# A change to a kernel

A Trainium2 kernel in Tile for eight cores. Each change is traced through the code before it is run; then its result is given, and at the end why.

## The reference

~~~python
import math
import jax, jax.numpy as jnp
from jax import lax
import numpy as np
D_MODEL = 1024
BATCH = 1
SEQ = 1024
DEPTH = 2
N_MIXERS = 2
EXPAND = 2
E = EXPAND * D_MODEL
A_HEADS = 4
A_DH = E // A_HEADS
A_CONV = 4
QKV_BLOCK = 4
CHUNK = 64
B_CONV = 3
PLE_DIM = 256
N_A = (DEPTH + 1) // 2
N_B = DEPTH // 2
ALPHA = (2.0 * DEPTH) ** 0.25
BETA = (8.0 * DEPTH) ** -0.25
LN_EPS = 1e-5
GN_EPS = 1e-6
kernel_name = "hybrid_mlstm_shortconv_deepnorm"
def _layer_norm(x, g, b):
    xf = x.astype(jnp.float32)
    mu = jnp.mean(xf, axis=-1, keepdims=True)
    var = jnp.mean(jnp.square(xf - mu), axis=-1, keepdims=True)
    y = (xf - mu) * lax.rsqrt(var + LN_EPS) * g.astype(jnp.float32) + b.astype(jnp.float32)
    return y.astype(x.dtype)
def _causal_dwconv(u, w):
    K = w.shape[0]
    return lax.conv_general_dilated(
        u, w[:, None, :].astype(u.dtype), window_strides=(1,), padding=[(K - 1, 0)],
        dimension_numbers=("NWC", "WIO", "NWC"), feature_group_count=u.shape[-1])
def _blockdiag(u, w):
    g, blk, _ = w.shape
    ub = u.reshape(u.shape[:-1] + (g, blk))
    return jnp.einsum("bsgi,gio->bsgo", ub, w.astype(u.dtype)).reshape(u.shape)
def _mlstm_cell(q, k, v, i_pre, f_pre):
    Bsz, S, _ = q.shape
    nc = S // CHUNK
    def heads(t):
        return t.astype(jnp.float32).reshape(Bsz, nc, CHUNK, A_HEADS, A_DH).transpose(1, 0, 3, 2, 4)
    def gates(t):
        return t.astype(jnp.float32).reshape(Bsz, nc, CHUNK, A_HEADS).transpose(1, 0, 3, 2)
    qh = heads(q)
    kh = heads(k) * (A_DH ** -0.5)
    vh = heads(v)
    ig = gates(i_pre)
    lf = jax.nn.log_sigmoid(gates(f_pre))
    causal = jnp.tril(jnp.ones((CHUNK, CHUNK), dtype=bool))
    def body(carry, xs):
        C, n, m = carry
        qc, kc, vc, igc, lfc = xs
        a = jnp.cumsum(lfc, axis=-1)
        Dm = a[..., :, None] - a[..., None, :] + igc[..., None, :]
        Dm = jnp.where(causal, Dm, -jnp.inf)
        g = a + m[..., None]
        mj = jnp.maximum(g, jnp.max(Dm, axis=-1))
        sc = jnp.einsum("bhjd,bhsd->bhjs", qc, kc) * jnp.exp(Dm - mj[..., None])
        inter = jnp.exp(g - mj)
        num = jnp.einsum("bhjs,bhsd->bhjd", sc, vc) \
            + inter[..., None] * jnp.einsum("bhjk,bhvk->bhjv", qc, C)
        den = jnp.sum(sc, axis=-1) + inter * jnp.einsum("bhjk,bhk->bhj", qc, n)
        h = num / jnp.maximum(jnp.abs(den), jnp.exp(-mj))[..., None]
        aL = a[..., -1]
        ws = aL[..., None] - a + igc
        m_new = jnp.maximum(aL + m, jnp.max(ws, axis=-1))
        decay = jnp.exp(ws - m_new[..., None])
        carry_scale = jnp.exp(aL + m - m_new)
        C_new = carry_scale[..., None, None] * C + jnp.einsum("bhsv,bhsk->bhvk", vc * decay[..., None], kc)
        n_new = carry_scale[..., None] * n + jnp.einsum("bhs,bhsk->bhk", decay, kc)
        return (C_new, n_new, m_new), h
    init = (jnp.zeros((Bsz, A_HEADS, A_DH, A_DH), jnp.float32),
            jnp.zeros((Bsz, A_HEADS, A_DH), jnp.float32),
            jnp.zeros((Bsz, A_HEADS), jnp.float32))
    _, hs = lax.scan(body, init, (qh, kh, vh, ig, lf))
    return hs.transpose(1, 0, 3, 2, 4).reshape(Bsz, S, A_HEADS, A_DH)
def _mlstm_branch(x, w_in, conv_w, conv_b, w_q, w_k, w_v, b_i, b_f, gn_w, skip, w_out):
    Bsz, S, _ = x.shape
    proj = x @ w_in.astype(x.dtype)
    xm, o_pre, z, gts = jnp.split(proj, [E, 2 * E, 3 * E], axis=-1)
    i_pre = gts[..., :A_HEADS] + b_i.astype(x.dtype)
    f_pre = gts[..., A_HEADS:] + b_f.astype(x.dtype)
    xc = jax.nn.silu(_causal_dwconv(xm, conv_w) + conv_b.astype(x.dtype))
    q = _blockdiag(xc, w_q)
    k = _blockdiag(xc, w_k)
    v = _blockdiag(xm, w_v)
    h = _mlstm_cell(q, k, v, i_pre, f_pre)
    mu = jnp.mean(h, axis=-1, keepdims=True)
    var = jnp.mean(jnp.square(h - mu), axis=-1, keepdims=True)
    hn = ((h - mu) * lax.rsqrt(var + GN_EPS)).reshape(Bsz, S, E) * gn_w.astype(jnp.float32)
    y = (jax.nn.sigmoid(o_pre.astype(jnp.float32)) * hn
         + skip.astype(jnp.float32) * xc.astype(jnp.float32)) * jax.nn.silu(z.astype(jnp.float32))
    return y.astype(x.dtype) @ w_out.astype(x.dtype)
def _shortconv_branch(x, w_in, conv_w, w_out):
    proj = x @ w_in.astype(x.dtype)
    bg, cg, hx, z = jnp.split(proj, 4, axis=-1)
    u = _causal_dwconv(cg * hx, conv_w)
    y = jax.nn.silu(z) * bg * u
    return y @ w_out.astype(x.dtype)
def setup_float32(seed: int = 0) -> dict:
    key = jax.random.key(0)
    ks = jax.random.split(key, 24)
    nrm = jax.random.normal
    f32 = jnp.float32
    return {
        "x": nrm(ks[0], (BATCH, SEQ, D_MODEL), f32),
        "p": nrm(ks[1], (DEPTH, BATCH, SEQ, PLE_DIM), f32),
        "a_w_in": nrm(ks[2], (N_A, D_MODEL, 3 * E + 2 * A_HEADS), f32) * D_MODEL ** -0.5,
        "a_conv_w": nrm(ks[3], (N_A, A_CONV, E), f32) * A_CONV ** -0.5,
        "a_conv_b": 0.01 * nrm(ks[4], (N_A, E), f32),
        "a_w_q": nrm(ks[5], (N_A, E // QKV_BLOCK, QKV_BLOCK, QKV_BLOCK), f32) * QKV_BLOCK ** -0.5,
        "a_w_k": nrm(ks[6], (N_A, E // QKV_BLOCK, QKV_BLOCK, QKV_BLOCK), f32) * QKV_BLOCK ** -0.5,
        "a_w_v": nrm(ks[7], (N_A, E // QKV_BLOCK, QKV_BLOCK, QKV_BLOCK), f32) * QKV_BLOCK ** -0.5,
        "a_b_i": 0.1 * nrm(ks[8], (N_A, A_HEADS), f32),
        "a_b_f": jnp.linspace(3.0, 6.0, A_HEADS, dtype=f32)[None, :] + 0.1 * nrm(ks[9], (N_A, A_HEADS), f32),
        "a_gn_w": 1.0 + 0.02 * nrm(ks[10], (N_A, E), f32),
        "a_skip": 1.0 + 0.02 * nrm(ks[11], (N_A, E), f32),
        "a_w_out": nrm(ks[12], (N_A, E, D_MODEL), f32) * (E ** -0.5) * BETA,
        "b_w_in": nrm(ks[13], (N_B, D_MODEL, 4 * E), f32) * D_MODEL ** -0.5,
        "b_conv_w": nrm(ks[14], (N_B, B_CONV, E), f32) * B_CONV ** -0.5,
        "b_w_out": nrm(ks[15], (N_B, E, D_MODEL), f32) * (E ** -0.5) * BETA,
        "ln_g": 1.0 + 0.02 * nrm(ks[16], (DEPTH, D_MODEL), f32),
        "ln_b": 0.02 * nrm(ks[17], (DEPTH, D_MODEL), f32),
        "ple_w": nrm(ks[18], (DEPTH, PLE_DIM, D_MODEL), f32) * PLE_DIM ** -0.5,
        "ple_gate_w": nrm(ks[19], (DEPTH, D_MODEL, D_MODEL), f32) * D_MODEL ** -0.5,
    }
def reference_float32(x, p, a_w_in, a_conv_w, a_conv_b, a_w_q, a_w_k, a_w_v, a_b_i, a_b_f, a_gn_w,
              a_skip, a_w_out, b_w_in, b_conv_w, b_w_out, ln_g, ln_b, ple_w, ple_gate_w):
    for i in range(DEPTH):
        j = i // N_MIXERS
        if i % N_MIXERS == 0:
            y = _mlstm_branch(x, a_w_in[j], a_conv_w[j], a_conv_b[j], a_w_q[j], a_w_k[j], a_w_v[j],
                              a_b_i[j], a_b_f[j], a_gn_w[j], a_skip[j], a_w_out[j])
        else:
            y = _shortconv_branch(x, b_w_in[j], b_conv_w[j], b_w_out[j])
        x = _layer_norm(ALPHA * x + y, ln_g[i], ln_b[i])
        gate = jax.nn.sigmoid(x @ ple_gate_w[i].astype(x.dtype))
        x = x + gate * (p[i].astype(x.dtype) @ ple_w[i].astype(x.dtype))
    return x
_drawn_inputs = setup_float32
def setup_float32(seed=0):
    import zlib
    import numpy as np
    out = dict(_drawn_inputs(seed))
    spreads = {}
    factors = {'a_conv_b': 8.0, 'a_b_i': 64.0, 'a_gn_w': 47.093, 'a_skip': 43.168}
    for name, (base, spread) in spreads.items():
        noise = np.random.default_rng([zlib.crc32(name.encode()), seed]).standard_normal(out[name].shape)
        drawn = base * np.exp(spread * noise) if base else spread * noise
        out[name] = __import__('jax').numpy.asarray(drawn.astype(out[name].dtype))
    for name, factor in factors.items():
        out[name] = (out[name] * factor).astype(out[name].dtype)
    return out
def setup_inputs():
    return {k: jnp.asarray(v).astype(jnp.bfloat16) for k, v in setup_float32(0).items()}
def reference(**inputs):
    out = reference_float32(**{k: v.astype(jnp.float32) for k, v in inputs.items()})
    return jax.tree.map(lambda v: v.astype(jnp.bfloat16), out)
~~~

## The kernel

This version passes the check below. Parts that the changes do not touch are left out, as marked.

~~~python
import contextlib
from concourse import bass, mybir
from concourse.kernels.custom_comms.operand import DstId, remote_transfer
from concourse.libnrt import (
    PhysicalAddress,
    get_dma_mask_from_physical,
    logical_to_physical_core_id,
)
from concourse.masks import make_identity
BF = mybir.dt.bfloat16
F32 = mybir.dt.float32
ALU = mybir.AluOpType
ACT = mybir.ActivationFunctionType
ALPHA = 4.0 ** 0.25
LN_EPS = 1e-5
GN_EPS = 1e-6
PAD = 4
def input_shard_spec():
    return {}
def kernel(tc, ins, outs):
    nc = tc.nc
    SP = nc.sync
    P = 128
    x_in, p_in = ins["x"][0], ins["p"]
    a_w = ins["a_w_in"][0].rearrange("(k p) n -> p k n", p=P)
    b_w = ins["b_w_in"][0].rearrange("(k p) n -> p k n", p=P)
    out = outs[0]
    spid = nc.sync.partition_id()
    vpid = nc.vector.partition_id()
    vpar = vpid % 2
    with contextlib.ExitStack() as st:
        W = st.enter_context(tc.tile_pool(name="W", bufs=1, side="left"))
        PS = st.enter_context(tc.tile_pool(name="PS", bufs=8, space=bass.MemoryType.PSUM))
        def bank(name):
            return PS.tile([P, 512], F32, name=name, tag="bank")
        def bank16(name):
            return PS.tile([P, 1024], BF, name=name, tag="bank")
        st.enter_context(tc.manual_schedule())
        vpid2 = (vpid // 2) * 2 + 1 - vpid % 2
        V_, S_, G_ = nc.vector, nc.scalar, nc.gpsimd
        mm = nc.tensor.matmul
        yall = W.tile([P, 2, 4, 4, 64], BF, name="yall")
        halo = W.tile([P, 12, 64], BF, name="halo")
        XO = 2 * (PAD + 1024)
        rx = W.tile([P, XO + 2048 + 4096], BF, name="rx")
        xm_o = rx[:, 0:XO].rearrange("p (c t) -> p c t", c=2)
        xc_o = rx[:, XO : XO + 2048].rearrange("p (c t) -> p c t", c=2)
        xT1 = rx[:, XO + 2048 : XO + 6144].rearrange("p (b k t) -> p b k t", b=8, k=8)
        ident = W.tile([P, P], BF, name="ident")
        identf = W.tile([P, P], F32, name="identf")
        rows = W.tile([P, P], BF, name="rows")
        rows2 = W.tile([P, P], BF, name="rows2")
        pen2 = W.tile([P, 2, 64], F32, name="pen2")
        vec2 = W.tile([P, P], F32, name="vec2")
        vall = W.tile([P, 7, 16], F32, name="vall")
        wsel = W.tile([P, 3, 4, 4], BF, name="wsel")
        wraw = W.tile([P, 3, 4, 4], BF, name="wraw")
        gb = W.tile([P, 2], BF, name="gb")
        pn = W.tile([P, 2, 256], BF, name="pn")
        epst = W.tile([P, 1], F32, name="epst")
        onesf = W.tile([P, P], F32, name="onesf")
        ones = W.tile([P, P], BF, name="ones")
        o512 = W.tile([P, P], BF, name="o512")
        o1024 = W.tile([P, P], BF, name="o1024")
        tri = W.tile([P, P], F32, name="tri")
        bdm = W.tile([P, 32, 4], BF, name="bdm")
        vecs = W.tile([P, 7, 4], F32, name="vecs")
        gnh = W.tile([P, 4], F32, name="gnh")
        lng2 = W.tile([P, 2, 8, 64], BF, name="lng2")
        lnb2 = W.tile([P, 2, 8, 64], BF, name="lnb2")
        xoT = W.tile([P, 8, P], BF, name="xoT")
        pTt = W.tile([P, 2, 2, P], BF, name="pTt")
        pleA = W.tile([P, 8, P], BF, name="pleA")
        pleB = W.tile([P, 8, P], BF, name="pleB")
        w_pl = W.tile([P, 2, 2, 1024], BF, name="w_pl")
        w_outA = W.tile([P, 16, 1024], BF, name="w_outA", tag="wo", bufs=1)
        w_gA = W.tile([P, 8, 1024], BF, name="w_gA", tag="wg", bufs=1)
        stX = contextlib.ExitStack()
        stL = contextlib.ExitStack()
        stE = contextlib.ExitStack()
        E = stE.enter_context(tc.tile_pool(name="E", bufs=1, side="right"))
        xT = E.tile([P, 8, 512], BF, name="xT")
        xown = E.tile([P, 8, 64], BF, name="xown")
        xTo = E.tile([P, 8, 8, 64], BF, name="xTo")
        w_xm = E.tile([P, 8, 256], BF, name="w_xm")
        w_g = E.tile([P, 8, 2], BF, name="w_g")
        w_o = E.tile([P, 8, 512], BF, name="w_o")
        w_z = E.tile([P, 8, 512], BF, name="w_z")
        Xp = stX.enter_context(tc.tile_pool(name="Xp", bufs=1, side="right"))
        xn = Xp.tile([P, 4, 1024], BF, name="xn")
        xn1 = Xp.tile([64, 1024], BF, name="xn1")
        nc.vector.memset(rows[:], 0.0)
        spid2 = (spid // 2) * 2 + 1 - spid % 2
        sh = spid // 2
        xr = x_in.rearrange("(b p) d -> p b d", p=P)
        for b in range(2):
            SP.dma_start(out=xn[:, b, :], in_=xr[:, b, :])
        SP.dma_start(out=xn1[:], in_=x_in[bass.ds(spid * 64 + 512, 64), :])
        SP.dma_start(out=xn[:, 2:4, :], in_=xr[:, 2:4, :])
        SP.dma_start(out=w_xm[:], in_=a_w[:, :, bass.ds(spid * 256, 256)])
        flatv = lambda nm: ins[nm].rearrange("u (c p) -> (u c) p", p=P)
        SP.dma_start(out=rows[0:64, :], in_=ins["a_conv_w"][0].rearrange("t (c p) -> (t c) p", p=P))
        SP.dma_start(out=rows[64:80, :], in_=flatv("a_conv_b"))
        SP.dma_start(out=rows[80:96, :], in_=flatv("a_gn_w"))
        SP.dma_start(out=rows[96:112, :], in_=flatv("a_skip"))
        SP.dma_start(out=w_g[:, :, 0:1], in_=a_w[:, :, bass.ds(sh + 6144, 1)])
        SP.dma_start(out=w_g[:, :, 1:2], in_=a_w[:, :, bass.ds(sh + 6148, 1)])
        AQ = nc.gpsimd
        gpid = nc.gpsimd.partition_id()
        gpar = gpid % 2
        V_.memset(ones[:], 1.0)
        pw = bank("warm")
        def warm_pe(n):
            for i in range(n):
                mm(pw[:, 0:P], lhsT=ones[:], rhs=ones[:], start=True, stop=True)
        warm_pe(20)
        make_identity(nc, ident[:])
        cc = st.enter_context(tc.collective(
            replica_groups=[list(range(8))], shared_outs=[rx[:], yall[:], halo[:]], sems=14))
        s_x, s_xm, s_xc, s_y0, s_y1, s_h, *s_f = cc.sems
        for j, nm in ((0, "a_w_q"), (1, "a_w_k"), (2, "a_w_v")):
            src = ins[nm][0].rearrange("(c g) i o -> (g i) c o", g=32)
            AQ.dma_start(out=wraw[:, j], in_=src[:, bass.ds((gpid // 2) * 4, 4), :])
        AQ.dma_start(out=gb[:, 0:1], in_=ins["a_b_i"][0, bass.ds(gpid // 2, 1)].partition_broadcast(P))
        AQ.dma_start(out=gb[:, 1:2], in_=ins["a_b_f"][0, bass.ds(gpid // 2, 1)].partition_broadcast(P))
        def transposes(b):
            pt = bank16("pt")
            for k in range(8):
                nc.tensor.transpose(pt[:, k * P : (k + 1) * P], xn[:, b, k * P : (k + 1) * P], ident[:])
            dst = xT[:, :, b * P : (b + 1) * P]
            src = pt[:].rearrange("p (k t) -> p k t", k=8)
            if b % 2:
                S_.copy(dst, src)
            else:
                V_.tensor_copy(dst, src)
        transposes(0)
        transposes(1)
        pt = bank16("pt1")
        for k in range(8):
            nc.tensor.transpose(pt[:, k * 64 : (k + 1) * 64], xn1[:, k * P : (k + 1) * P], ident[0:64, 0:64])
        V_.tensor_copy(xown[:], pt[:, 0:512].rearrange("p (k t) -> p k t", k=8))
        inc_x = cc.remote_dma_broadcast_einops(rx[:, XO + 2048 : XO + 6144].rearrange("p (b f) -> p b f", b=8),
                                               xown[:].rearrange("p k t -> p (k t)"),
                                               remote_sem=s_x, repeat="R p f -> S p R f")
        G_.memset(w_z[0:1, 0, 0:1], 0.0)
        for w_t, base in ((w_z, 4096), (w_o, 2048)):
            SP.dma_start(out=w_t[:, :, 0:256], in_=a_w[:, :, bass.ds(spid * 256 + base, 256)])
            SP.dma_start(out=w_t[:, :, 256:512], in_=a_w[:, :, bass.ds(spid2 * 256 + base, 256)])
        V_.memset(bdm[:], 1.0)
        V_.memset(epst[:], LN_EPS)
        V_.memset(onesf[:], 1.0)
        V_.memset(o512[:], 1.0 / 512)
        V_.memset(o1024[:], 1.0 / 1024)
        V_.memset(halo[:, 8:12, :], 0.0)
        V_.memset(rows2[:], 0.0)
        V_.memset(pen2[:], 0.0)
        G_.affine_select(out=tri[:], in_=onesf[:], pattern=[[1, P]], compare_op=ALU.is_ge,
                         fill=0.0, base=0, channel_multiplier=-1)
        make_identity(nc, identf[:])
        G_.affine_select(out=bdm[:], in_=bdm[:], pattern=[[-4, 32], [0, 4]], compare_op=ALU.is_ge,
                         fill=0.0, base=0, channel_multiplier=1)
        G_.affine_select(out=bdm[:], in_=bdm[:], pattern=[[4, 32], [0, 4]], compare_op=ALU.is_ge,
                         fill=0.0, base=3, channel_multiplier=-1)
        G_.affine_select(out=pen2[:], in_=pen2[:], pattern=[[64, 2], [1, 64]], compare_op=ALU.is_ge,
                         fill=1e30, base=0, channel_multiplier=-1)
        gblk = (2 * (gpid % 4) + gpid // 4, 8 + 2 * (gpid % 4) + 1 - gpid // 4)
        for v in range(2):
            AQ.dma_start(out=pn[64 * v : 64 * v + 64],
                         in_=p_in[:, 0, bass.ds(gblk[v] * 64, 64), :].rearrange("l t d -> t l d"))
        AQ.dma_start(out=rows2[0:16, :], in_=flatv("ln_g"))
        AQ.dma_start(out=rows2[16:32, :], in_=flatv("ln_b"))
# ... lines 172 to 174 left out
        wob = ins["b_w_out"][0].rearrange("(k p) n -> p k n", p=P)
        SP.dma_start(out=w_pl[:], in_=ins["ple_w"].rearrange("l (k p) n -> p l k n", p=P))
        L = stL.enter_context(tc.tile_pool(name="L1", bufs=1, side="left"))
        xm = L.tile([P, 2, PAD + 1024], BF, name="xm")
        xc = L.tile([P, 2, 1024], BF, name="xc")
        V_.memset(xm[:, :, 0:PAD], 0.0)
        def proj_xm(th, cs=range(2)):
            for c in cs:
                pp = bank("pxm")
                for k in range(8):
                    mm(pp[:], lhsT=w_xm[:, k, c * P : (c + 1) * P], rhs=x_th(th, k),
                       start=k == 0, stop=k == 7)
                S_.copy(xm[:, c, PAD + th * 512 : PAD + (th + 1) * 512], pp[:])
        par_view = lambda t: t.rearrange("p k (m u r) -> p k m u r", u=2, r=64)
        x_th = lambda th, k: xT1[:, :, k, :] if th else xT[:, k, :]
        def own_x(th):
            src = xT1.rearrange("p (m u) k r -> p k m u r", u=2) if th else par_view(xT[:])
            G_.tensor_copy(xTo[:, :, 4 * th : 4 * th + 4, :], src[:, :, :, bass.ds(gpar, 1), :])
        warm_pe(8)
        for b in range(2, 4):
            transposes(b)
        warm_pe(14)
        proj_xm(0)
        own_x(0)
        pt = bank16("ptv")
        nc.tensor.transpose(pt[:, 0:P], rows[:], ident[:])
        V_.tensor_copy(vall[:].rearrange("p a c -> p (a c)"), pt[:, 0:112])
        V_.tensor_copy(vecs[:, :, 0:2], vall[:, :, bass.ds(vpid * 2, 2)])
        V_.tensor_copy(vecs[:, :, 2:4], vall[:, :, bass.ds(vpid2 * 2, 2)])
        cw = lambda c, t: vecs[:, t, c : c + 1]
        cb = lambda c: vecs[:, 4, c : c + 1]
        skp = lambda c: vecs[:, 6, c : c + 1]
        bcw = lambda t, c: vec2[:, 32 + 16 * t + c : 33 + 16 * t + c]
        def conv(th, c):
            tag, nb = ("f32a", 2) if th == 0 else (("f32b", 1), ("f32c", 1))[c]
            acc = L.tile([P, 512], F32, name="acc", tag=tag, bufs=nb)
            for t in (3, 2, 1, 0):
                o = PAD - 3 + t + th * 512
                if t == 3:
                    V_.tensor_scalar_mul(acc[:], xm[:, c, o : o + 512], cw(c, t))
                else:
                    V_.scalar_tensor_tensor(out=acc[:], in0=xm[:, c, o : o + 512], scalar=cw(c, t),
                                            in1=acc[:], op0=ALU.mult, op1=ALU.add)
            return acc
        def silu_xc(th, c, acc):
            S_.activation(xc[:, c, th * 512 : (th + 1) * 512], acc[:], ACT.Silu, bias=cb(c))
        stX.close()
        L = stL.enter_context(tc.tile_pool(name="L", bufs=1, side="left", reuse_waits="tile"))
        cc.wait_inc(s_x, inc_x, acquire=[rx[:, XO + 2048 : XO + 6144]])
        own_x(1)
        wqT = L.tile([P, 4, P], BF, name="wqT")
        wkT = L.tile([P, 4, P], BF, name="wkT")
        wvB = L.tile([P, 4, P], BF, name="wvB")
        Mq = L.tile([P, 4, P], BF, name="Mq")
        G_.tensor_copy(wsel[:, :, 0:2, :], wraw[:, :, bass.ds(gpar * 2, 2), :])
        G_.tensor_copy(wsel[:, :, 2:4, :], wraw[:, :, bass.ds(2 - gpar * 2, 2), :])
        bds = [wvB] + [L.tile([P, 4, P], BF, name="bd", bufs=2) for _ in range(2)]
        for j, bd in ((2, wvB), (0, bds[1]), (1, bds[2])):
            for c in range(4):
                G_.tensor_tensor(out=bd[:, c, :].rearrange("p (g o) -> p g o", o=4), in0=bdm[:],
                                 in1=wsel[:, j, c : c + 1, :].to_broadcast([P, 32, 4]), op=ALU.mult)
        a00 = conv(0, 0)
        proj_xm(1, (0,))
        pg = bank("pg")
        for b in range(4):
            for k in range(8):
                mm(pg[:, 2 * b : 2 * b + 2], lhsT=xT[:, k, b * P : (b + 1) * P], rhs=w_g[:, k, :],
                   start=k == 0, stop=k == 7)
        for b in range(8):
            for k in range(8):
                o = 64 * (b % 2)
                mm(pg[o : o + 64, 8 + 2 * (b // 2) : 10 + 2 * (b // 2)], lhsT=xT1[:, b, k, :], rhs=w_g[:, k, :],
                   start=k == 0, stop=k == 7)
        gbf = L.tile([P, 2], F32, name="gbf")
        V_.tensor_copy(gbf[:], gb[:])
        pgv = pg[:, 0:16].rearrange("p (b q) -> p q b", q=2)
        ig = L.tile([P, 8], F32, name="ig")
        fg = L.tile([P, 8], F32, name="fg")
        V_.tensor_scalar_add(ig[:], pgv[:, 0, :], gbf[:, 0:1])
        V_.tensor_scalar_add(fg[:], pgv[:, 1, :], gbf[:, 1:2])
        na = L.tile([P, 8], F32, name="na")
        V_.scalar_tensor_tensor(out=na[:], in0=fg[:], scalar=-1.0, in1=fg[:], op0=ALU.mult, op1=ALU.min)
        ex = L.tile([P, 8], F32, name="ex")
        S_.activation(ex[:], na[:], ACT.Exp)
        proj_xm(1, (1,))
        ln = L.tile([P, 8], F32, name="ln")
        S_.activation(ln[:], ex[:], ACT.Ln, bias=1.0)
        G = L.tile([P, 4, 512], BF, name="G")
        X = L.tile([P, 4, 512], BF, name="X")
        zs = L.tile([P, 4, 512], BF, name="zs", tag="bfa", bufs=1)
        def proj_own(w_t, c):
            pp = bank("poz")
            for k in range(8):
                mm(pp[:], lhsT=w_t[:, k, c * P : (c + 1) * P],
                   rhs=xTo[:, k, :, :].rearrange("p m r -> p (m r)"), start=k == 0, stop=k == 7)
            return pp
        def proj_z(c):
            S_.activation(zs[:, c, :], proj_own(w_z, c)[:], ACT.Silu)
        tos = {}
        def proj_o(c):
            tos[c] = L.tile([P, 512], BF, name="to", bufs=2)
            S_.activation(tos[c][:], proj_own(w_o, c)[:], ACT.Tanh, scale=0.5)
        def make_g(c):
            to = tos[c]
            V_.scalar_tensor_tensor(out=G[:, c, :], in0=to[:], scalar=1.0, in1=zs[:, c, :],
                                    op0=ALU.add, op1=ALU.mult)
            V_.tensor_scalar_mul(G[:, c, :], G[:, c, :], gnh[:, c : c + 1])
        xms = lambda c: (xm[:] if c < 2 else xm_o)[:, c % 2, :]
        xcs = lambda c: (xc[:] if c < 2 else xc_o)[:, c % 2, :]
        V = L.tile([P, 8, 512], BF, name="V")
        vsum = L.tile([P, 8], F32, name="vsum")
        vmean = L.tile([P, 8], F32, name="vmean")
        def make_v(s):
            pp = bank("pv")
            for c in range(4):
                mm(pp[:, c * P : (c + 1) * P], lhsT=xms(c)[:, PAD + s * P : PAD + (s + 1) * P],
                   rhs=wvB[:, c, :], start=True, stop=True)
            S_.activation(V[:, s, :], pp[:], ACT.Copy, accum_out=vsum[:, s : s + 1])
            V_.tensor_scalar_mul(vmean[:, s : s + 1], vsum[:, s : s + 1], 1.0 / 512)
            V_.tensor_scalar(out=V[:, s, :], in0=V[:, s, :], scalar1=vmean[:, s : s + 1], scalar2=None,
                             op0=ALU.subtract)
        silu_xc(0, 0, a00)
        silu_xc(0, 1, conv(0, 1))
        V_.memset(w_gA[0:1, 0, 0:1], 0.0)
        SP.dma_start(out=w_gA[:, 0:4, :], in_=gwa[0][:, 0:4, :])
        SP.dma_start(out=w_outA[:, 0:2, :], in_=woa[:, 0:2, :])
        proj_z(0)
        proj_z(1)
        silu_xc(1, 0, conv(1, 0))
        lf = L.tile([P, 8], F32, name="lf")
        V_.scalar_tensor_tensor(out=lf[:], in0=fg[:], scalar=0.0, in1=ln[:], op0=ALU.min, op1=ALU.subtract)
        lfp = L.tile([P, 8], F32, name="lfp")
        V_.memset(lfp[:], 0.0)
        V_.tensor_tensor_scan(out=lfp[:, 1:8], data0=onesf[:, 0:7], data1=lf[:, 0:7], initial=0.0,
                              op0=ALU.mult, op1=ALU.add)
        proj_z(2)
        silu_xc(1, 1, conv(1, 1))
        def swap_send(src, dst, sem):
            for arm in tc.SwitchCoreId([mybir.EngineType.Pool], n=256):
                lg = arm.logical % 8
                base = arm.logical - lg
                peer = logical_to_physical_core_id(base + (lg ^ 1), arm.node_id_4, trn_type="TRN2")
                pa = PhysicalAddress.from_phys(peer)
                mask = get_dma_mask_from_physical(arm.pa.phys, peer)
                cc.remote_dma_fused([remote_transfer(
                    dst_ids=[DstId(rid=pa.rid, pnc=pa.pnc)], dma_engine_mask=mask, remote_sem=sem.sem,
                    src=src[:], dst=dst[:])])
        def swap_wait(dst, sem):
            for arm in tc.SwitchCoreId([mybir.EngineType.Pool], n=256):
                lg = arm.logical % 8
                peer = logical_to_physical_core_id(arm.logical - lg + (lg ^ 1), arm.node_id_4, trn_type="TRN2")
                mask = get_dma_mask_from_physical(arm.pa.phys, peer)
                cc.wait_inc(sem, bin(mask).count("1"), acquire=[dst[:]])
        swap_send(xm, xm_o, s_xm)
        swap_wait(xm_o, s_xm)
        G_.tensor_copy(xoT[:, :, 0:64], xT[:, :, bass.ds(gblk[0] * 64, 64)])
        G_.tensor_copy(xoT[:, :, 64:128], xT1[:, bass.ds(gblk[1] - 8, 1), :, :].rearrange("p b k t -> p (b k) t"))
        swap_send(xc, xc_o, s_xc)
        G_.memset(w_gA[0:1, 4, 0:1], 0.0)
        SP.dma_start(out=w_gA[:, 4:8, :], in_=gwa[0][:, 4:8, :])
        for k0, k1 in ((2, 4), (4, 8), (8, 12), (12, 16)):
            G_.memset(w_outA[0:1, k0, 0:1], 0.0)
            SP.dma_start(out=w_outA[:, k0:k1, :], in_=woa[:, k0:k1, :])
        swap_wait(xc_o, s_xc)
        for bd, dstT in zip(bds[1:], (wqT, wkT)):
            pt = bank16("ptw")
            for c in range(4):
                nc.tensor.transpose(pt[:, c * P : (c + 1) * P], bd[:, c, :], ident[:])
            S_.copy(dstT[:], pt[:, 0:512].rearrange("p (c t) -> p c t", c=4))
        pA = bank("pA")
        mm(pA[:, 0:8], lhsT=tri[:], rhs=lf[:], start=True, stop=False)
        mm(pA[:, 0:8], lhsT=onesf[:], rhs=lfp[:], start=False, stop=True)
        Ac = L.tile([P, 8], F32, name="Ac")
        V_.tensor_copy(Ac[:], pA[:, 0:8])
        bg_ = L.tile([P, 8], F32, name="bgate")
        V_.tensor_sub(bg_[:], ig[:], Ac[:])
        V_.tensor_scalar_mul(gnh[:], vecs[:, 5, :], 0.5)
        for s in range(4):
            make_v(s)
        proj_z(3)
        pT = bank("pTg")
        nc.tensor.transpose(pT[0:8, 0:P], bg_[:], identf[:])
        nc.tensor.transpose(pT[0:8, P : 2 * P], Ac[:], identf[:])
        bT = L.tile([8, 2, P], F32, name="bT")
        V_.tensor_copy(bT[:], pT[0:8, 0 : 2 * P].rearrange("p (q t) -> p q t", q=2))
        cm = L.tile([8, P], F32, name="cm")
        V_.tensor_tensor_scan(out=cm[:], data0=bT[:, 0, :], data1=bT[:, 0, :], initial=0.0,
                              op0=ALU.max, op1=ALU.max)
        for s in range(4, 8):
            make_v(s)
        xco = L.tile([P, 4, 8, 64], BF, name="xco", tag="bfb", bufs=1)
        V_.tensor_copy(xco[:, 0:2], par_view(xc[:])[:, :, :, bass.ds(vpar, 1), :])
        proj_o(0)
        pq = bank("pq")
        nc.tensor.transpose(pq[0:1, 0:8], cm[:, P - 1 : P], identf[0:8, 0:8])
        bm = L.tile([1, 8], F32, name="bm")
        V_.tensor_copy(bm[:], pq[0:1, 0:8])
        pmx = L.tile([1, 8], F32, name="pmx")
        V_.memset(pmx[:], 0.0)
        V_.tensor_tensor_scan(out=pmx[:, 1:8], data0=bm[:, 0:7], data1=bm[:, 0:7], initial=0.0,
                              op0=ALU.max, op1=ALU.max)
        wexp = L.tile([P, 1], F32, name="wexp")
        S_.activation(wexp[:], epst[:], ACT.Exp)
        make_g(0)
        pm = bank("pm")
        for c in range(4):
            mm(pm[:, c * P : (c + 1) * P], lhsT=wqT[:, c, :], rhs=wkT[:, c, :], start=True, stop=True)
        V_.tensor_scalar_mul(Mq[:].rearrange("p c t -> p (c t)"), pm[:], 512.0 ** -0.5)
        V_.tensor_copy(xco[:, 2:4], par_view(xc_o)[:, :, :, bass.ds(vpar, 1), :])
        xcf = xco[:].rearrange("p c m r -> p c (m r)")
        for c in range(4):
            G_.tensor_scalar(out=X[:, c, :], in0=xcf[:, c, :], scalar1=skp(c), scalar2=None, op0=ALU.mult)
            G_.tensor_tensor(out=X[:, c, :], in0=X[:, c, :], in1=zs[:, c, :], op=ALU.mult)
        proj_o(1)
        pq2 = bank("pq2")
        nc.tensor.transpose(pq2[0:8, 0:1], pmx[:], identf[0:1, 0:1])
        pmT = L.tile([8, 1], F32, name="pmT")
        V_.tensor_copy(pmT[:], pq2[0:8, 0:1])
        Mr = L.tile([8, 3, P], BF, name="Mr")
        mf = L.tile([8, P], F32, name="mf")
# ... lines 395 to 398 left out
        MMo = L.tile([8, 3, 64], BF, name="MMo")
        V_.tensor_copy(MMo[:], Mr[:].rearrange("p q (u r) -> p q u r", u=2)[:, :, bass.ds(vpar, 1), :])
        make_g(1)
        proj_o(2)
        Mb = L.tile([P, 8, 64], F32, name="Mb")
        Mbm = L.tile([P, 8, 64], F32, name="Mbm", tag="f32b", bufs=1)
        encm = L.tile([P, 8, 64], F32, name="encm", tag="f32c", bufs=1)
        for hb in range(2):
            pb = bank("pb")
            for m in range(4):
                sl_ = ident[0:8, 4 * hb + m : 4 * hb + m + 1].to_broadcast([8, P])
                mm(pb[:, m * P : (m + 1) * P], lhsT=sl_, rhs=MMo[:, 0:2, :].rearrange("p q r -> p (q r)"),
                   start=True, stop=False, skip_group_check=True)
                mm(pb[:, m * P + 64 : (m + 1) * P], lhsT=sl_, rhs=MMo[:, 2, :], start=False, stop=True,
                   skip_group_check=True)
            pbv = pb[:].rearrange("p (m q r) -> p m q r", m=4, q=2)
            sl = slice(4 * hb, 4 * hb + 4)
            V_.tensor_copy(Mb[:, sl, :], pbv[:, :, 0, :])
            S_.activation(encm[:, sl, :], pbv[:, :, 1, :], ACT.Exp, scale=-1.0)
        qp = L.tile([P, 4, 512], BF, name="qp")
        V_.tensor_tensor(out=Mbm[:], in0=Mb[:], in1=pen2[:, bass.ds(vpar, 1), :].to_broadcast([P, 8, 64]), op=ALU.add)
        spans = [[], []]
        tot = [0, 0]
# ... lines 422 to 426 left out
        Dh = [L.tile([P, tot[hf]], BF, name=f"D{hf}") for hf in range(2)]
        def decay(hf, blocks=range(8)):
            for i, (o, n) in enumerate(spans[hf]):
                if i not in blocks:
                    continue
                m0 = max(i, 4 * hf)
                bia = bg_[:, i : i + 1]
                if i >= 4 * hf:
                    S_.activation(Dh[hf][:, o : o + 64], Mbm[:, i, :], ACT.Exp, bias=bia, scale=-1.0)
                    o, n, m0 = o + 64, n - 64, m0 + 1
                if n:
                    S_.activation(Dh[hf][:, o : o + n], Mb[:, m0 : m0 + n // 64, :].rearrange("p m r -> p (m r)"),
                                  ACT.Exp, bias=bia, scale=-1.0)
        for c in range(4):
            pp = bank("pqp")
            mm(pp[:], lhsT=Mq[:, c, :], rhs=xcf[:, c, :], start=True, stop=True)
            if c % 2:
                V_.tensor_copy(qp[:, c, :], pp[:])
# ... lines 445 to 450 left out
        C = st.enter_context(tc.tile_pool(name="C", bufs=1, side="right", reuse_waits="tile"))
# ... lines 452 to 459 left out
        def load_chunk(i, pool, tag, bufs, gate=False):
            key = order[i]
            t = pool.tile([P, 8, 512], BF, name="ch", tag=tag, bufs=bufs)
            if gate:
                G_.memset(t[0:1, 0, 0:1], 0.0)
            c0 = col0[key[0]] + key[1] * 512
            SP.dma_start(out=t[:], in_=b_w[:, :, c0 : c0 + 512])
            chunks[key] = t
        for i in range(3):
            load_chunk(i, C, "ch", NC1)
        decay(1, range(4))
        warm = L.tile([P, 2], F32, name="warm")
        y = L.tile([P, 8, 4, 64], BF, name="y", tag="bfb", bufs=1)
        ev = encm[:].rearrange("p m r -> p (m r)")
        def scores(hf, blocks=None):
            for i, (o, n) in enumerate(spans[hf]):
                if blocks is not None and i not in blocks:
                    continue
                pp = bank("psc")
                t0 = max(i, 4 * hf) * 64
                for c in range(4):
                    mm(pp[:, 0:n], lhsT=xcs(c)[:, i * P : (i + 1) * P], rhs=qp[:, c, t0 : t0 + n],
                       start=c == 0, stop=c == 3)
                V_.tensor_mul(Dh[hf][:, o : o + n], pp[:, 0:n], Dh[hf][:, o : o + n])
        def av(hf, pp, c0, lhs, first):
            for i, (o, n) in enumerate(spans[hf]):
                mm(pp[:, c0 + 256 - n : c0 + 256], lhsT=lhs(i), rhs=Dh[hf][:, o : o + n],
                   start=first and i == 0, stop=i == len(spans[hf]) - 1, skip_group_check=True)
        def denominator(hf):
            pden = bank("pden")
            av(hf, pden, 0, lambda i: ones[:], True)
            dd = L.tile([P, 256], F32, name="dd", tag="f32a", bufs=2)
            dde = L.tile([P, 256], F32, name="dde", bufs=2)
            V_.scalar_tensor_tensor(out=dd[:], in0=pden[:, 0:256], scalar=-1.0, in1=ev[:, 256 * hf : 256 * hf + 256],
                                    op0=ALU.mult, op1=ALU.max)
            V_.tensor_tensor(out=dd[:], in0=pden[:, 0:256], in1=dd[:], op=ALU.max)
            V_.scalar_tensor_tensor(out=dde[:], in0=dd[:], scalar=GN_EPS, in1=dd[:], op0=ALU.mult, op1=ALU.mult)
            return dde
        def numerator(hf):
            sq = L.tile([P, 4, 256], BF, name="sq", tag="bfa", bufs=1)
            t2 = L.tile([P, 4, 256], BF, name="t2", bufs=2)
            hs = slice(256 * hf, 256 * hf + 256)
            for c2 in range(2):
                pp = bank("pnum")
                for c in range(2):
                    av(hf, pp, 256 * c, lambda i: V[:, i, (2 * c2 + c) * P : (2 * c2 + c + 1) * P], c == 0)
                pv = pp[:].rearrange("p (c t) -> p c t", c=2)
                S_.activation(sq[:, 2 * c2 : 2 * c2 + 2, :], pv, ACT.Square)
                V_.tensor_mul(t2[:, 2 * c2 : 2 * c2 + 2, :], pv, G[:, 2 * c2 : 2 * c2 + 2, hs])
            return sq, t2
        def variance(hf, sq, dde):
            pvar = bank("pvar")
            for c in range(4):
                mm(pvar[:, 0:256], lhsT=o512[:], rhs=sq[:, c, :], start=c == 0, stop=c == 3)
            rs = L.tile([P, 256], F32, name="rs", tag="f32a", bufs=2)
            V_.tensor_add(rs[:], pvar[:, 0:256], dde[:])
            rsb = L.tile([P, 256], BF, name="rsb", bufs=2)
            S_.activation(rsb[:], rs[:], ACT.Abs_reciprocal_sqrt)
            return rsb
        def finish_y(hf, t2, rsb):
            V_.tensor_mul(t2[:], t2[:], rsb[:].unsqueeze(1).to_broadcast([P, 4, 256]))
            yv = y[:, 4 * hf : 4 * hf + 4, :, :].rearrange("p m c r -> p c m r")
            for c2, q0 in ((0, vpar * 2), (1, 2 - vpar * 2)):
                cs = slice(2 * c2, 2 * c2 + 2)
                V_.tensor_add(yv[:, bass.ds(q0, 2)], t2[:, cs, :].rearrange("p c (m r) -> p c m r", r=64),
                              X[:, cs, 256 * hf : 256 * hf + 256].rearrange("p c (m r) -> p c m r", r=64))
        def own_dest(par, m):
            return m if par == 0 else (m + 4) % 8
        def phys_of(arm, r):
            return logical_to_physical_core_id(arm.logical - arm.logical % 8 + r, arm.node_id_4, trn_type="TRN2")
        def send_y(f, sem):
            for arm in tc.SwitchCoreId([mybir.EngineType.Pool], n=256):
                lg = arm.logical % 8
                for m in range(4 * f, 4 * f + 4):
                    peer = phys_of(arm, own_dest(lg % 2, m))
                    pa = PhysicalAddress.from_phys(peer)
                    cc.remote_dma_fused([remote_transfer(
                        dst_ids=[DstId(rid=pa.rid, pnc=pa.pnc)],
                        dma_engine_mask=get_dma_mask_from_physical(arm.pa.phys, peer), remote_sem=sem.sem,
                        src=y[:, m], dst=yall[:, f, lg // 2])])
        def recv_y(f, sem):
            for arm in tc.SwitchCoreId([mybir.EngineType.Pool], n=256):
                lg = arm.logical % 8
                par = (lg // 4 + f) % 2
                n = sum(bin(get_dma_mask_from_physical(phys_of(arm, r), arm.pa.phys)).count("1")
                        for r in range(par, 8, 2))
                cc.wait_inc(sem, n, acquire=[yall[:, f]])
        scores(0)
        make_g(3)
# ... lines 549 to 562 left out
        pt = bank16("ptp")
# ... lines 564 to 572 left out
        def embed(l, dst):
            for hb in range(2):
                pp = bank("pple")
                for d in range(4):
                    for k in range(2):
                        mm(pp[:, d * P : (d + 1) * P], lhsT=w_pl[:, l, k, (4 * hb + d) * P : (4 * hb + d + 1) * P],
                           rhs=pTt[:, l, k, :], start=k == 0, stop=k == 1)
                S_.mul(dst[:, 4 * hb : 4 * hb + 4, :].rearrange("p d t -> p (d t)"), pp[:], 0.5)
# ... lines 581 to 583 left out
        T = st.enter_context(tc.tile_pool(name="T", bufs=1, side="left", reuse_waits="tile"))
# ... lines 585 to 588 left out
        def late_chunks(i0, i1):
            for i in range(i0, i1):
                load_chunk(i, *((C, "ch", NC1) if i < 14 else (T, "ch2", NC2)))
        def flat(t):
            return t.rearrange("p d t -> p (d t)")
        hv = lambda t, u: t[:, :, 64 * u : 64 * u + 64]
        def out_proj(w_t, rhs, pacc, kts, dmajor=()):
            for kt, d in [(kt, d) for kt in kts for d in range(8)] + [(kt, d) for d in range(8) for kt in dmajor]:
                mm(pacc[d // 6][:, d % 6 * 64 : d % 6 * 64 + 64], lhsT=w_t[:, kt, d * P : (d + 1) * P], rhs=rhs(kt),
                   start=kt == 0 and d % 6 == 0, stop=kt == 15, skip_group_check=True)
        def out_a(u, *a):
            out_proj(w_outA, lambda kt: yall[:, u, kt // 4, kt % 4, :], *a)
        class Norm:
            def __init__(self, l, u, pacc, xres, dst):
                self.l, self.u, self.dst = l, u, dst
                self.r = T.tile([P, 8, 64], BF, name="ln_r", bufs=2)
                self.s2 = T.tile([P, 8, 64], BF, name="ln_s", bufs=2)
                for h, sl in enumerate((slice(0, 6), slice(6, 8))):
                    V_.scalar_tensor_tensor(out=self.r[:, sl], in0=hv(xres, u)[:, sl], scalar=ALPHA,
                                            in1=pacc[h][:, 0 : (384, 128)[h]].rearrange("p (d t) -> p d t", t=64),
                                            op0=ALU.mult, op1=ALU.add)
                    S_.activation(self.s2[:, sl], self.r[:, sl], ACT.Square)
            def stats(self):
                self.pst = [bank("pst"), bank("pst")]
                for pst, src in zip(self.pst, (self.r, self.s2)):
                    for d in range(8):
                        mm(pst[:, 0:64], lhsT=o1024[:], rhs=src[:, d, :], start=d == 0, stop=d == 7)
            def apply(self):
                nm = T.tile([P, 64], BF, name="ln_m", bufs=2)
                mq = T.tile([P, 64], F32, name="ln_q", bufs=2)
                rr = T.tile([P, 64], BF, name="ln_rr", bufs=2)
                t = T.tile([P, 8, 64], BF, name="ln_t", bufs=2)
# ... lines 621 to 633 left out
                V_.tensor_add(dst[:, b], t[:, b], lnb2[:, l, b])
        def gate(u, w_t, x1, ks=range(8), pp=None, ds=range(8)):
            pp = pp or [bank("pgt"), bank("pgt")]
            for k in ks:
                for d in ds:
                    mm(pp[d // 4][:, d % 4 * 64 : d % 4 * 64 + 64], lhsT=w_t[:, k, d * P : (d + 1) * P],
                       rhs=hv(x1, u)[:, k, :], start=k == 0 and d % 4 == 0, stop=k == 7, skip_group_check=True)
            return pp
        halves = (range(0, 4), range(4, 8))
        def with_ple(u, x1, ple):
            xp = T.tile([P, 8, 64], BF, name="xp", bufs=2)
            V_.tensor_add(xp[:], hv(ple, u), hv(x1, u))
            return xp
        def gated(u, pp, xp, ple, dst):
            th_ = T.tile([P, 8, 64], BF, name="th", bufs=2)
            for h in range(2):
                sl = slice(4 * h, 4 * h + 4)
                S_.activation(flat(th_[:, sl]), pp[h][:, 0:256], ACT.Tanh, scale=0.5)
                V_.tensor_mul(th_[:, sl], th_[:, sl], hv(ple, u)[:, sl])
                V_.tensor_add(dst[:, sl], th_[:, sl], xp[:, sl])
        x1 = T.tile([P, 8, P], BF, name="x1")
        x2 = T.tile([P, 8, P], BF, name="x2")
# ... lines 656 to 664 left out
        w_outB = W.tile([P, 16, 1024], BF, name="w_outB", tag="wo", bufs=1)
        def load_out_b(q):
            SP.dma_start(out=w_outB[:, 4 * q : 4 * q + 4, :], in_=wob[:, 4 * q : 4 * q + 4, :])
# ... lines 668 to 679 left out
        def chunk_mm(key, pp, t0, t1):
            ch = chunks[key]
            for d in range(4):
                for k in range(8):
                    mm(pp[:, d * P + t0 : d * P + t1], lhsT=ch[:, k, d * P : (d + 1) * P],
                       rhs=x2[:, k, t0:t1], start=k == 0, stop=k == 7)
        g = T.tile([P, 16, 2, 66], BF, name="g")
        u_ = T.tile([P, 16, 2, 64], BF, name="u_")
# ... lines 688 to 691 left out
        w_gB = W.tile([P, 8, 1024], BF, name="w_gB", tag="wg", bufs=1)
        gated(1, pg1, xp1, pleA, hv(x2, 1))
        def conv_b(gi):
            uf = T.tile([P, 4, 2, 62], F32, name="uf", bufs=2)
            for d in range(4):
                c = 4 * gi + d
                V_.tensor_scalar_mul(uf[:, d], g[:, c, :, 4:66], bcw(2, c))
                V_.scalar_tensor_tensor(out=uf[:, d], in0=g[:, c, :, 3:65], scalar=bcw(1, c), in1=uf[:, d],
                                        op0=ALU.mult, op1=ALU.add)
                V_.scalar_tensor_tensor(out=u_[:, c, :, 2:], in0=g[:, c, :, 2:64], scalar=bcw(0, c), in1=uf[:, d],
                                        op0=ALU.mult, op1=ALU.add)
        for gi in range(4):
# ... lines 704 to 711 left out
            cgs = T.tile([P, 4, P], BF, name="cgs", bufs=2)
# ... lines 713 to 719 left out
            if gi == 3:
                gl = T.tile([P, 2, 16, 2], BF, name="gl")
                V_.tensor_copy(gl[:].rearrange("p v c t -> p c v t"), g[:, :, :, 64:66])
                inc = cc.remote_dma_broadcast_einops(halo[:, 0:8, :], gl[:].rearrange("p v c t -> p (v c t)"),
                                                     remote_sem=s_h, repeat="R p f -> S p R f")
                cc.wait_inc(s_h, inc, acquire=[halo[:]])
                late_chunks(13, 16)
                for k0, k1 in ((8, 12), (12, 14), (14, 16)):
# ... lines 728 to 733 left out
        bz = T.tile([P, 16, P], BF, name="bz")
        bzv = bz[:].rearrange("p c (v t) -> p c v t", v=2)
        for gi in range(4):
            pz, pbg = bank("pb_z"), bank("pb_b")
            chunk_mm(("z", gi), pz, 0, P)
            zsb = T.tile([P, 4, P], BF, name="zsb", bufs=2)
# ... lines 740 to 749 left out
            if gi == 2:
# ... lines 751 to 754 left out
                ue = T.tile([P, 16, 2, 2], F32, name="ue")
                ut = T.tile([P, 16, 2, 2], F32, name="ut")
# ... lines 757 to 763 left out
        warm2 = T.tile([P, 1], F32, name="warm2")
        S_.activation(warm2[:], epst[:], ACT.Abs_reciprocal_sqrt)
        def out_b(u, *a):
            out_proj(w_outB, lambda kt: bz[:, kt, 64 * u : 64 * u + 64], *a)
        x3 = T.tile([P, 8, P], BF, name="x3")
        fin = rx[:, 0:8192].rearrange("p (h s d) -> p h s d", h=2, s=8)
        ov = out[0].rearrange("(v s p) d -> v p s d", v=2, p=64)
        def out_t(u, pp, xp):
            oT = T.tile([P, 8, 64], BF, name="oT", bufs=2)
            gated(u, pp, xp, pleB, oT[:])
            return oT
        def back(oT, hb):
            px = bank16("px")
            for d in range(4):
                nc.tensor.transpose(px[0:64, d * P : (d + 1) * P], oT[:, 4 * hb + d, :], ident[:])
            return px
        def send_out(u, hb, px):
# ... lines 781 to 783 left out
            for arm in tc.SwitchCoreId([mybir.EngineType.Pool], n=256):
# ... lines 785 to 793 left out
                else:
                    for far in range(2):
                        n = sum(bin(get_dma_mask_from_physical(phys_of(arm, r), root)).count("1")
                                for r in range(max(1, 4 * far), 4 * far + 4))
                        cc.wait_inc(sems[far], n, acquire=[fin[us, hb, 4 * far : 4 * far + 4, :]])
        pac1, pac0 = [[bank("pbc"), bank("pbc")] for _ in range(2)]
        out_b(1, pac1, range(16))
# ... lines 801 to 831 left out
~~~

## The check

Each version is built for the chip and then run in the instruction-level simulator with its race detector on. The run must end, and the outputs must be finite and agree with the reference within bounds. A version can fail by a data race, a semaphore race, a deadlock, NaN or inf, wrong values, a read of memory that it has not written, or a refusal by the build. The simulator fills memory that was never written with NaN and refuses most reads of bytes that still belong to an earlier tile. Tile gives a tile its slot at its first write; tiles of one tag take their slots in the order in which the code first writes them, while other ready work may be reordered; a deadlock over slots is found when the kernel is built.

## Change 1, to the kernel above

~~~diff
--- before.py
+++ after.py
@@ -42,10 +42,13 @@
         yall = W.tile([P, 2, 4, 4, 64], BF, name="yall")
         halo = W.tile([P, 12, 64], BF, name="halo")
         XO = 2 * (PAD + 1024)
-        rx = W.tile([P, XO + 2048 + 4096], BF, name="rx")
+        XF = 512 + 16
+        rx = W.tile([P, XO + 2048 + 8 * XF], BF, name="rx")
         xm_o = rx[:, 0:XO].rearrange("p (c t) -> p c t", c=2)
         xc_o = rx[:, XO : XO + 2048].rearrange("p (c t) -> p c t", c=2)
-        xT1 = rx[:, XO + 2048 : XO + 6144].rearrange("p (b k t) -> p b k t", b=8, k=8)
+        rx_x = rx[:, XO + 2048 : XO + 2048 + 8 * XF]
+        xT1 = rx_x.rearrange("p (b f) -> p b f", b=8)[:, :, 0:512].rearrange("p b (k t) -> p b k t", k=8)
+        g_x = rx_x.bitcast(F32).rearrange("p (b f) -> p b f", b=8)[:, :, 256:264]
         ident = W.tile([P, P], BF, name="ident")
         identf = W.tile([P, P], F32, name="identf")
         rows = W.tile([P, P], BF, name="rows")
@@ -80,7 +83,8 @@
         stE = contextlib.ExitStack()
         E = stE.enter_context(tc.tile_pool(name="E", bufs=1, side="right"))
         xT = E.tile([P, 8, 512], BF, name="xT")
-        xown = E.tile([P, 8, 64], BF, name="xown")
+        xown = E.tile([P, XF], BF, name="xown")
+        w_g8 = E.tile([P, 8, 8], BF, name="w_g8")
         xTo = E.tile([P, 8, 8, 64], BF, name="xTo")
         w_xm = E.tile([P, 8, 256], BF, name="w_xm")
         w_g = E.tile([P, 8, 2], BF, name="w_g")
@@ -91,10 +95,10 @@
         xn1 = Xp.tile([64, 1024], BF, name="xn1")
         nc.vector.memset(rows[:], 0.0)
         spid2 = (spid // 2) * 2 + 1 - spid % 2
-        sh = spid // 2
         xr = x_in.rearrange("(b p) d -> p b d", p=P)
         for b in range(2):
             SP.dma_start(out=xn[:, b, :], in_=xr[:, b, :])
+        SP.dma_start(out=w_g8[:], in_=a_w[:, :, 6144:6152])
         SP.dma_start(out=xn1[:], in_=x_in[bass.ds(spid * 64 + 512, 64), :])
         SP.dma_start(out=xn[:, 2:4, :], in_=xr[:, 2:4, :])
         SP.dma_start(out=w_xm[:], in_=a_w[:, :, bass.ds(spid * 256, 256)])
@@ -103,8 +107,6 @@
         SP.dma_start(out=rows[64:80, :], in_=flatv("a_conv_b"))
         SP.dma_start(out=rows[80:96, :], in_=flatv("a_gn_w"))
         SP.dma_start(out=rows[96:112, :], in_=flatv("a_skip"))
-        SP.dma_start(out=w_g[:, :, 0:1], in_=a_w[:, :, bass.ds(sh + 6144, 1)])
-        SP.dma_start(out=w_g[:, :, 1:2], in_=a_w[:, :, bass.ds(sh + 6148, 1)])
         AQ = nc.gpsimd
         gpid = nc.gpsimd.partition_id()
         gpar = gpid % 2
@@ -138,9 +140,14 @@
         pt = bank16("pt1")
         for k in range(8):
             nc.tensor.transpose(pt[:, k * 64 : (k + 1) * 64], xn1[:, k * P : (k + 1) * P], ident[0:64, 0:64])
-        V_.tensor_copy(xown[:], pt[:, 0:512].rearrange("p (k t) -> p k t", k=8))
-        inc_x = cc.remote_dma_broadcast_einops(rx[:, XO + 2048 : XO + 6144].rearrange("p (b f) -> p b f", b=8),
-                                               xown[:].rearrange("p k t -> p (k t)"),
+        xo = xown[:, 0:512].rearrange("p (k t) -> p k t", k=8)
+        V_.tensor_copy(xo, pt[:, 0:512].rearrange("p (k t) -> p k t", k=8))
+        pt = bank("pgo")
+        for h in range(2):
+            for k in range(8):
+                mm(pt[64 * h : 64 * h + 64, 0:8], lhsT=xo[:, k, :], rhs=w_g8[:, k, :], start=k == 0, stop=k == 7)
+        V_.tensor_copy(xown[:].bitcast(F32)[:, 256:264], pt[:, 0:8])
+        inc_x = cc.remote_dma_broadcast_einops(rx_x.rearrange("p (b f) -> p b f", b=8), xown[:],
                                                remote_sem=s_x, repeat="R p f -> S p R f")
         G_.memset(w_z[0:1, 0, 0:1], 0.0)
         for w_t, base in ((w_z, 4096), (w_o, 2048)):
@@ -190,11 +197,11 @@
         def own_x(th):
             src = xT1.rearrange("p (m u) k r -> p k m u r", u=2) if th else par_view(xT[:])
             G_.tensor_copy(xTo[:, :, 4 * th : 4 * th + 4, :], src[:, :, :, bass.ds(gpar, 1), :])
-        warm_pe(8)
         for b in range(2, 4):
             transposes(b)
         warm_pe(14)
         proj_xm(0)
+        G_.tensor_copy(w_g[:], w_g8[:].rearrange("p k (q h) -> p k q h", h=4)[:, :, :, bass.ds(gpid // 2, 1)].rearrange("p k q h -> p k (q h)"))
         own_x(0)
         pt = bank16("ptv")
         nc.tensor.transpose(pt[:, 0:P], rows[:], ident[:])
@@ -220,7 +227,7 @@
             S_.activation(xc[:, c, th * 512 : (th + 1) * 512], acc[:], ACT.Silu, bias=cb(c))
         stX.close()
         L = stL.enter_context(tc.tile_pool(name="L", bufs=1, side="left", reuse_waits="tile"))
-        cc.wait_inc(s_x, inc_x, acquire=[rx[:, XO + 2048 : XO + 6144]])
+        cc.wait_inc(s_x, inc_x, acquire=[rx_x])
         own_x(1)
         wqT = L.tile([P, 4, P], BF, name="wqT")
         wkT = L.tile([P, 4, P], BF, name="wkT")
@@ -240,18 +247,18 @@
             for k in range(8):
                 mm(pg[:, 2 * b : 2 * b + 2], lhsT=xT[:, k, b * P : (b + 1) * P], rhs=w_g[:, k, :],
                    start=k == 0, stop=k == 7)
-        for b in range(8):
-            for k in range(8):
-                o = 64 * (b % 2)
-                mm(pg[o : o + 64, 8 + 2 * (b // 2) : 10 + 2 * (b // 2)], lhsT=xT1[:, b, k, :], rhs=w_g[:, k, :],
-                   start=k == 0, stop=k == 7)
         gbf = L.tile([P, 2], F32, name="gbf")
         V_.tensor_copy(gbf[:], gb[:])
-        pgv = pg[:, 0:16].rearrange("p (b q) -> p q b", q=2)
+        pgv = pg[:, 0:8].rearrange("p (b q) -> p q b", q=2)
+        gxv = g_x.rearrange("p (m u) (q h) -> p u q h m", u=2, h=4)
         ig = L.tile([P, 8], F32, name="ig")
         fg = L.tile([P, 8], F32, name="fg")
-        V_.tensor_scalar_add(ig[:], pgv[:, 0, :], gbf[:, 0:1])
-        V_.tensor_scalar_add(fg[:], pgv[:, 1, :], gbf[:, 1:2])
+        for q, t in enumerate((ig, fg)):
+            V_.tensor_scalar_add(t[:, 0:4], pgv[:, q, :], gbf[:, q : q + 1])
+            for o in range(2):
+                hs = slice(64 * o, 64 * o + 64)
+                V_.tensor_scalar_add(t[hs, 4:8], gxv[hs, o, q, bass.ds(vpid // 2, 1), :].rearrange("p h m -> p (h m)"),
+                                     gbf[hs, q : q + 1])
         na = L.tile([P, 8], F32, name="na")
         V_.scalar_tensor_tensor(out=na[:], in0=fg[:], scalar=-1.0, in1=fg[:], op0=ALU.mult, op1=ALU.min)
         ex = L.tile([P, 8], F32, name="ex")
~~~

### Trace

1. The hunks in order.
 - `rx` grows to `XO + 2048 + 8 * XF` with XF = 528. `rx_x`, a strided `xT1` and the F32 view `g_x` are defined on it.
 - `xown` becomes [P, 528]; `w_g8` [P, 8, 8] is new in pool E.
 - `sh` and two `w_g` DMAs go; a DMA into `w_g8` comes.
 - `xown` is filled in two parts, the second from a new PSUM tile `pgo` (tag "bank"); the broadcast moves 528 columns on `s_x`.
 - `warm_pe(8)` goes; GpSimd now writes `w_g`.
 - The wait acquires `rx_x`.
 - 64 matmuls into `pg` go; `ig` and `fg` columns 4 to 7 come from `g_x`.

2. Sizes. XO = 2 * 1028 = 2056, so `rx_x` starts at element 4104, which is byte 8208, a multiple of 4. Its length is 4224 elements, or 2112 floats, or 8 blocks of 264 floats. Block b holds x in bf16 0 to 511 and gates in floats 256 to 263, which are bf16 512 to 527. The row is 8328 elements, an even count, so the F32 row step of 4164 is whole. The late view `fin = rx[:, 0:8192]` still fits.

3. Does anything send unwritten bytes of `xown`? `V_.tensor_copy(xo, ...)` writes 0 to 511, and `xown[:].bitcast(F32)[:, 256:264]` writes 512 to 527 on all 128 partitions. Together they make 528, and the broadcast source is `xown[:]`, so every byte has a writer. The destination is [P, 8, 528], matching the source per slot.

4. The `pgo` matmuls. For h = 0, k = 0..7 write partitions 0-63, columns 0:8, with start at k = 0 and stop at k = 7. For h = 1 the same runs on 64-127. `lhsT=xo[:, k, :]` is [128, 64] and `rhs=w_g8[:, k, :]` is [128, 8], both bf16. Does the second start clear the first sum? The Trainium skill's PSUM page gives the zero region as the bank times the quadrants written; M = 64 at 64 covers quadrants 2 and 3 only, and the first group has stopped anyway. Both halves contract over all 128 rows, so no different row tiles share the bank. The Vector copy reads [128, 8] from PSUM after both groups.

5. `w_g8` source: `a_w[:, :, 6144:6152]`; the row width is 3 * 2048 + 8 = 6152, so the slice ends exactly at the edge. The DMA is printed before the matmul and Tile adds the wait. E is open until after the reads shown.

6. PSUM slots. In first-write order: warm, pt(0), pt(1), pt1, pgo, pt(2), pt(3), pxm c=0 make 8; pxm c=1 is the ninth. Could it wait on `warm` for ever? The last printed user of `pw` is `warm_pe(14)`, which stands before `proj_xm(0)`, and pt(0) frees on its copies. No cycle follows: each earlier tile's readers depend only on earlier work.

7. `w_g` on GpSimd. `"p k (q h) -> p k q h", h=4` puts column q*4 + h, so columns 0-3 are the i gates and 4-7 the f gates. `bass.ds(gpid // 2, 1)` picks the head; for core 5 it is head 2, columns 2 and 6, which equal old columns 6146 and 6150. The merged shape is [P, 8, 2], equal to `w_g`. It is SBUF to SBUF, legal for GpSimd. `w_g` is read only by `pg` matmuls later, so the new writer comes before its reader under the same name.

8. Merges with a non-matching step. `"p k q h -> p k (q h)"` and `"p h m -> p (h m)"` merge a size-1 dim, and `xT1[:, bass.ds(gblk[1] - 8, 1), :, :].rearrange("p b k t -> p (b k) t")` now merges b of step 528 over k covering 512. Would the merge be refused? Each of these b or h dims has count 1, so its step carries no address; the merged result has one step in each case. Only a merge that ignores the count of 1 would fail, and no printed line shows that. A small doubt about the builder remains.

9. Other readers of `xT1`. `x_th(1, k)` gives [P, 8, 64] with step 528, 512 columns in token order. `own_x(1)` splits b as (m u), which needs only equal steps, and they are equal at 528. The gate columns are skipped by `[:, :, 0:512]`, so x is not contaminated.

10. Gate mapping. Core b holds tokens 512 + 64b. Block s = 4 + m, partition 64o + j, needs core 2m + o, row j. `gxv` splits b into (m u), so `gxv[hs, o, q, head, :]` on partitions 64o..64o+63 reads u = o and m = 0..3. The sender duplicated its 64 rows on both halves, so row j is present at partition 64o + j. First case o = 0, m = 0: core 0, tokens 512-575. Middle, o = 1, m = 1: core 3, tokens 704-767. Last, o = 1, m = 3: core 7, tokens 960-1023, block 7. The old matmul put b at partition half b % 2, column pair b // 2, the same place. Both q values use `gbf[:, q]`, and columns 0:4 from `pgv` cover blocks 0-3. All eight columns of `ig` and `fg` are written.

11. Legality of those adds: out [64, 4], in [64, 4] of F32 in SBUF with float step 528, scalar [64, 1], all starting at partition 0 or 64. There is only one tensor input, with the pointer scalar on the same quadrant, so the Vector page's quadrant rule is met.

12. Is the Vector read of `g_x` ordered after the remote write? The wait acquires all of `rx_x`, whose bytes include `g_x`; Tile makes readers of the acquired bytes depend on it. The view differs only in dtype over the same tile. `inc_x` comes from the same call that sends. At the end, remote writes into `fin` on `rx` come after y has been exchanged, and y depends on `ig`, so the `g_x` reads precede them.

13. Removed parts: `warm_pe(8)` only wrote `pw`, carrying no wait anyone needs. `sh` has no remaining printed user. Space grows by 256 bytes in W and 160 in E per partition; the total cannot be formed from the printed lines.

14. Weighing. No certain fault is met. The riskiest new access is the Vector read of `g_x`, closed by `cc.wait_inc(s_x, inc_x, acquire=[rx_x])` and by the duplicated halves of `pgo`. The remaining doubts are space and the size-1 merges at build time. The forecast is that the version passes.

Verdict before the run: it passes the check (chance of passing: 83 in 100).

### Result

The version produced NaN or inf.

~~~text
concourse.bass_interp.WorkerFailure: Worker process crashed during simulation: 1 (exit code 1), 6 (exit code 1), 8 (exit code 1)
Worker 1 raised bass_rust.NonfiniteError: xown_142 has 6 nan elements, 0.00887784090909091%
(The other workers' errors are in this exception's `raised`, and on stderr.)
~~~

## Trying a fix

The message counts 6 NaN elements in `xown`, 0.00887784 percent, on worker 1. That fraction is 6 / (128 * 528), so the tile is counted as bf16 elements. `V_.tensor_copy(xown[:].bitcast(F32)[:, 256:264], pt[:, 0:8])` stores F32 gates there, and the broadcast reads `xown[:]` as BF. The low 16 bits of a finite F32 number are arbitrary; where bits 7 to 14 are all set, the half reads as NaN or inf. With 1024 low halves about four such cases are expected, and the duplicated 64 rows make the count even. The line with the bitcast set it off. A repair can ship the gates as finite bf16 values: a rounded part and a remainder fill the same 16 columns.

~~~diff
--- before.py
+++ after.py
@@ -49,5 +49,5 @@
         rx_x = rx[:, XO + 2048 : XO + 2048 + 8 * XF]
         xT1 = rx_x.rearrange("p (b f) -> p b f", b=8)[:, :, 0:512].rearrange("p b (k t) -> p b k t", k=8)
-        g_x = rx_x.bitcast(F32).rearrange("p (b f) -> p b f", b=8)[:, :, 256:264]
+        g_x = rx_x.rearrange("p (b f) -> p b f", b=8)[:, :, 512:528]
         ident = W.tile([P, P], BF, name="ident")
         identf = W.tile([P, P], F32, name="identf")
@@ -147,5 +147,6 @@
             for k in range(8):
                 mm(pt[64 * h : 64 * h + 64, 0:8], lhsT=xo[:, k, :], rhs=w_g8[:, k, :], start=k == 0, stop=k == 7)
-        V_.tensor_copy(xown[:].bitcast(F32)[:, 256:264], pt[:, 0:8])
+        V_.tensor_copy(xown[:, 512:520], pt[:, 0:8])
+        V_.tensor_sub(xown[:, 520:528], pt[:, 0:8], xown[:, 512:520])
         inc_x = cc.remote_dma_broadcast_einops(rx_x.rearrange("p (b f) -> p b f", b=8), xown[:],
                                                remote_sem=s_x, repeat="R p f -> S p R f")
@@ -251,5 +252,5 @@
         V_.tensor_copy(gbf[:], gb[:])
         pgv = pg[:, 0:8].rearrange("p (b q) -> p q b", q=2)
-        gxv = g_x.rearrange("p (m u) (q h) -> p u q h m", u=2, h=4)
+        gxv = [g_x[:, :, 8 * w : 8 * w + 8].rearrange("p (m u) (q h) -> p u q h m", u=2, h=4) for w in range(2)]
         ig = L.tile([P, 8], F32, name="ig")
         fg = L.tile([P, 8], F32, name="fg")
@@ -258,6 +259,7 @@
             for o in range(2):
                 hs = slice(64 * o, 64 * o + 64)
-                V_.tensor_scalar_add(t[hs, 4:8], gxv[hs, o, q, bass.ds(vpid // 2, 1), :].rearrange("p h m -> p (h m)"),
-                                     gbf[hs, q : q + 1])
+                gh, gl_ = [v[hs, o, q, bass.ds(vpid // 2, 1), :].rearrange("p h m -> p (h m)") for v in gxv]
+                V_.tensor_scalar_add(t[hs, 4:8], gh, gbf[hs, q : q + 1])
+                V_.tensor_add(t[hs, 4:8], t[hs, 4:8], gl_)
         na = L.tile([P, 8], F32, name="na")
         V_.scalar_tensor_tensor(out=na[:], in0=fg[:], scalar=-1.0, in1=fg[:], op0=ALU.mult, op1=ALU.min)
~~~

Every element of `xown` and of the received blocks is now a finite bf16 number, so the NaN count should be zero. The two parts keep about 16 significant bits of a gate, well inside the inputs' precision. No tile grows, and the transfer keeps 528 columns. The new adds take two SBUF inputs starting at the same partition. What remains is a fault later in the run that the early stop hid, which looks less likely. Chance of passing: 88 in 100.

The patched version passed the check.

The run confirms that no NaN or inf remains and that the outputs stay within bounds; the patched version was not run on a chip. The patch only satisfies the check: `xown` and the received blocks now hold finite bf16 values in both parts, while the bits that the unpatched version moves would give the right fp32 gates through `g_x`. It gives up the exact F32 payload for about 16 significant bits and adds Vector instructions. The hunks were tested only together.

## Why change 1 failed

The rule that decides the case comes from the check printed above: a NaN or inf fails a version, and the run shows that it is counted in the tile's bf16 elements, not in the F32 view of the writer. The message names the tile and not the instruction; likely the broadcast's read of `xown[:]` raised it.

Before the change, `xown` held only transposed x in bf16, and the gate sums stayed F32 from `pg` through `ig` and `fg`, so no F32 bits were stored in a bf16 tile.

On a chip (not run) only the checker objects: the DMA moves BF to BF without a cast, and `g_x` restores the same fp32 bits.

The trace in hindsight. Step 3 is the place. It asked only whether all 528 columns of `xown` have a writer, and took written bytes for acceptable bytes. The type under which they are next read was not checked. Step 12 came closest with "The view differs only in dtype over the same tile" and treated that as harmless.

The printed code showed it: `xown = E.tile([P, XF], BF, name="xown")`, an F32 write through a bitcast, and a broadcast whose source is the plain `xown[:]`. At about 1 low half in 256, such a pattern was to be expected on most cores, not a rare accident.

Step 14 therefore named the wrong riskiest access, and its "No certain fault is met" and its forecast rest on that gap. The sizes in step 2, the gate mapping in step 10 and the bank count in step 6 hold. The merge doubt of step 8 did not occur: the program was built and ran, and the patched version, which keeps those merges, passed.

To carry over. Where a change packs fp32 values into a bf16 tile through a bitcast, check every read of those bytes under the bf16 type, the transfer's source included: the low halves can be NaN patterns to the simulator although the fp32 values are finite.
